# A change to a kernel

A Trainium2 kernel in raw Bass. Each change is traced through the code before it is run; then its result is given, and at the end why.

## The inputs

From the reference program:

~~~python
D_MODEL = 2048
BATCH = 1
SEQ = 512
DEPTH = 2
N_MIXERS = 4
MIX_WIDTH = D_MODEL
GROUP_WIDTH = MIX_WIDTH // N_MIXERS
HEAD_DIM = 128
N_HEADS = GROUP_WIDTH // HEAD_DIM
GLA_DK = HEAD_DIM // 2
GLA_DV = HEAD_DIM
GLA_RANK = 16
GLA_GATE_NORM = 16.0
GLA_CHUNK = 64
SWA_KV_HEADS = N_HEADS // 2
SWA_WINDOW = 128
DIFF_DQK = HEAD_DIM // 2
DIFF_BLOCK = 128
GDN_CONV = 4
GDN_CHUNK = 64
NORM_EPS = 1e-6
PROJ_SIZES = (
    N_HEADS * GLA_DK, N_HEADS * GLA_DK, N_HEADS * GLA_DV, GLA_RANK, GROUP_WIDTH,
    N_HEADS * HEAD_DIM, SWA_KV_HEADS * HEAD_DIM, SWA_KV_HEADS * HEAD_DIM, GROUP_WIDTH,
    N_HEADS * 2 * DIFF_DQK, N_HEADS * 2 * DIFF_DQK, N_HEADS * HEAD_DIM, GROUP_WIDTH,
    3 * GROUP_WIDTH, N_HEADS, N_HEADS, GROUP_WIDTH,
)
PROJ_WIDTH = 7192
kernel_name = "hybrid_parallel_heads_gla_swa_diff_gdn"
_drawn_inputs = setup_inputs
def setup_inputs(seed: int = 0) -> dict:
    key = jax.random.key(seed)
    ks = jax.random.split(key, 20)
    f32 = jnp.float32
    nrm = lambda k, shape: jax.random.normal(k, shape, f32)
    dt = jnp.exp(jax.random.uniform(ks[17], (DEPTH, N_HEADS), f32) * (math.log(0.1) - math.log(0.001)) + math.log(0.001))
    return {
        'x': nrm(ks[0], (BATCH, SEQ, D_MODEL)),
        'norm_g': 1.0 + 0.02 * nrm(ks[1], (DEPTH, D_MODEL)),
        'w_in': nrm(ks[2], (DEPTH, D_MODEL, PROJ_WIDTH)) * D_MODEL ** -0.5,
        'w_out': nrm(ks[3], (DEPTH, MIX_WIDTH, D_MODEL)) * MIX_WIDTH ** -0.5,
        'gla_w_lr2': nrm(ks[4], (DEPTH, GLA_RANK, N_HEADS * GLA_DK)) * GLA_RANK ** -0.5,
        'gla_b_lr2': 0.1 * nrm(ks[5], (DEPTH, N_HEADS * GLA_DK)),
        'gla_norm_g': 1.0 + 0.02 * nrm(ks[6], (DEPTH, GLA_DV)),
        'swa_q_norm_g': 1.0 + 0.02 * nrm(ks[7], (DEPTH, HEAD_DIM)),
        'swa_k_norm_g': 1.0 + 0.02 * nrm(ks[8], (DEPTH, HEAD_DIM)),
        'swa_sinks': nrm(ks[9], (DEPTH, N_HEADS)),
        'diff_q_norm_g': 1.0 + 0.02 * nrm(ks[10], (DEPTH, DIFF_DQK)),
        'diff_k_norm_g': 1.0 + 0.02 * nrm(ks[11], (DEPTH, DIFF_DQK)),
        'diff_lambda': 0.1 * nrm(ks[12], (DEPTH, 4, DIFF_DQK)),
        'diff_subln_g': 1.0 + 0.02 * nrm(ks[13], (DEPTH, HEAD_DIM)),
        'gdn_conv_w': nrm(ks[14], (DEPTH, GDN_CONV, 3 * GROUP_WIDTH)) * GDN_CONV ** -0.5,
        'gdn_A_log': jnp.log(jax.random.uniform(ks[15], (DEPTH, N_HEADS), f32, 1.0, 16.0)),
        'gdn_dt_bias': dt + jnp.log(-jnp.expm1(-dt)),
        'gdn_norm_g': 1.0 + 0.02 * nrm(ks[16], (DEPTH, HEAD_DIM)),
    }
def setup_inputs(seed=0):
    import zlib
    import numpy as np
    out = dict(_drawn_inputs(seed))
    spreads = {}
    factors = {'gla_b_lr2': 3.2,
     'gla_norm_g': 6.782,
     'swa_q_norm_g': 8.0,
     'swa_k_norm_g': 8.0,
     'diff_q_norm_g': 8.0,
     'diff_k_norm_g': 8.0,
     'diff_lambda': 4.35,
     'diff_subln_g': 8.0,
     'gdn_norm_g': 7.168,
     'swa_sinks': 64.0}
    for name, (base, spread) in spreads.items():
        noise = np.random.default_rng([zlib.crc32(name.encode()), seed]).standard_normal(out[name].shape)
        drawn = base * np.exp(spread * noise) if base else spread * noise
        out[name] = __import__('jax').numpy.asarray(drawn.astype(out[name].dtype))
    for name, factor in factors.items():
        out[name] = (out[name] * factor).astype(out[name].dtype)
    return out
~~~

## The kernel

This version passes the check below. Parts that the changes do not touch are left out, as marked.

~~~python
import math
from contextlib import ExitStack
import concourse.bass as bass
import numpy as np
from concourse import mybir
F32 = mybir.dt.float32
F32R = mybir.dt.float32r
U8 = mybir.dt.uint8
ALU = mybir.AluOpType
ACT = mybir.ActivationFunctionType
AX = mybir.AxisListType
P = 128
DEPTH, SEQ, D_MODEL = 2, 512, 2048
TILES = SEQ // P
KT = D_MODEL // P
GW = 512
HEADS, HD, DK = 4, 128, 64
CH = 64
# ... lines 19 to 38 left out
SLOT = dict(dq=4, dk=5, dv=8, dz=3, bz=4, az=5, aq=6, av=7, bq=11, bkv=9, cq=3, ck=11, cv=12, cz=5)
# ... lines 40 to 47 left out
PC = dict(norm=0, y=16, gq_b=32, gk_b=33, gq_c=34, gk_c=35, conv=36)
# ... lines 49 to 54 left out
class Steps:
    def __init__(self, sem, steps, before=0):
        self.sem, self.steps, self.before = sem, steps, before
        self.place = {s: i + 1 for i, s in enumerate(steps)}
        assert len(self.place) == len(steps)
        self.given = 0
    def at(self, layer, step):
        return layer * len(self.steps) + (self.before + self.place[step])
    def before_layer(self, layer):
        return layer * len(self.steps) + self.before
    def one(self, step):
        assert self.steps[self.given % len(self.steps)] == step, (self.steps[self.given % len(self.steps)], step)
        self.given += 1
        return 1
def names(fmt, *ranges):
    out = [""]
    for r in ranges:
        out = [f"{a}{'.' if a else ''}{x}" for a in out for x in r]
    return [fmt + x for x in out] if fmt else out
T = range(TILES)
H = range(HEADS)
# ... lines 76 to 96 left out
def gdn_dve():
    y = "y0 y1 y2 y3".split()
    out = ["0.kn", "1.kn"] + [f"{t}.dx{h}" for t in (0, 1) for h in H]
    for u in TWOS:
# ... lines 101 to 105 left out
        out += [f"{t}.nt{h}" for t in (a, b) for h in H] + [f"{a}.qk", f"{b}.qk", f"u{u}.up", f"u{u}.first"]
        out += [f"u{u}.{x}{i}" for i in SUBST for x in ("row", "part", "sum")]
        out += [f"u{u}.in{i}" for i in range(P // BLK)] + [f"{a}.vn", f"{a}.r"]
        out += [f"{a-1}.{x}" for x in y] if u else [f"{t}.g3" for t in T]
        out += [f"u{u}.xt", f"{b}.vn", f"u{u}.x", f"{a}.qn"]
        out += [f"u{u}.tt1", f"{b}.r", f"{b}.qn"] + ([f"{a}.{x}" for x in "rn0 rn1 rn2 rn qs".split()] if u else []) + [f"{a}.w"]
        out += ([f"{a}.s{h}" for h in range(3)] if u else []) + [f"{a}.s", f"{a}.o"]
        out += [f"{a+2}.dx{h}" for h in H] if u + 1 < len(TWOS) else []
        out += [f"{t}.{x}" for t in (a, b) for x in ("redq", "cq")]
        out += [f"{b}.{x}" for x in "rn0 rn1 rn2 rn qs".split()] + [f"{a}.redo", f"{a}.mo"] + ([f"{a+2}.kn"] if u + 1 < len(TWOS) else []) + [f"{b}.w"]
# ... lines 116 to 127 stand in the diff
        out += ([f"{t-1}.pv"] if t else []) + [f"{t}.{x}" for x in "s0 s1 pt0 pt1".split()]
    return out + [f"{TILES-1}.pv"]
def swa_act():
    return [f"{t}.{x}" for t in T for x in ("gate p0 p1 p2 p3 es" if t else "gate p0 p1 p2 p3 es PT0").split()]
def swa_dve():
    out = []
    for t in T:
        out += [f"{t}.{x}" for x in ("b0 b1 b2 b3" if t == 0 else "b0 b1 b2 b3 cm").split()]
        out += [f"{t}.{x}" for x in "mx mxs nm es g3 den rd".split()]
        out += [f"{t}.{x}" for x in ("PT1 y0 y1 y2 y3" if t == 0 else "PTp PTo y0 y1 y2 y3").split()]
# ... lines 138 to 144 left out
LONG_STAGES = {3: 20, 2: 19}
# ... lines 146 to 161 left out
def dif_dve():
    out = []
    for t in reversed(T):
        redo, y = ([f"{t+1}.redo"], [f"{t+1}.y{h}" for h in H]) if t < TILES - 1 else ([], [])
# ... lines 166 to 176 left out
def hybrid_trunk(nc, x, wstream, wsmall, pcol, prow, wlr, cf, masks, out, rows, hops):
    ctx = ExitStack()
    with ctx:
        def sb(name, shape, dt=F32):
            return ctx.enter_context(nc.sbuf_tensor(name, shape, dt))
        def sem(name):
            return ctx.enter_context(nc.semaphore(name))
# ... lines 184 to 206 left out
        eps_t = sb("eps_t", [P, 1])
        xr = sb("xr", [P, TILES, BLK])
        xr_half = sb("xr_half", [P, TILES])
        def slot(n):
            return slots[:, n - FIRST_SLOT]
# ... lines 212 to 217 left out
        def unit(n, k):
            return slot(n)[:, k].rearrange("p (h c) -> p h c", h=HEADS)
        gen = [general[:, i].rearrange("p (h c) -> p h c", h=HEADS) for i in range(2)]
        ident = cf_sb[:, 0:128]
        upto, after, upto_all, after_all = (cf_sb[:, 128 * i:128 * i + 128] for i in range(1, 5))
# ... lines 223 to 236 left out
        banks = ctx.enter_context(nc.psum_tensor("mix", [P, 4, GW], F32))
        mix = [banks[:, i] for i in range(4)]
        mh = [m.rearrange("p (h c) -> p h c", h=HEADS) for m in mix]
# ... lines 240 to 252 left out
        Y7 = slot(7)[CH:P, 2].rearrange("p (n c) -> p n c", n=8)
# ... lines 254 to 257 left out
        gs = [dict(ss=general[:, 0, 64 * i:64 * i + 8], lnk=general[:, 0, 64 * i + 8:64 * i + 12],
                   rk=general[:, 0, 64 * i + 12:64 * i + 16], irk=general[:, 0, 64 * i + 16:64 * i + 20],
                   nb=general[:, 0, 64 * i + 20:64 * i + 24], cq=general[:, 0, 64 * i + 24:64 * i + 28],
                   redo=general[:, 0, 64 * i + 28:64 * i + 32], mo=general[:, 0, 64 * i + 32:64 * i + 36])
              for i in range(2)]
# ... lines 263 to 272 stand in the diff
        W = dict(QT=slot(QT_SLOT), KT=s6[:, 0:1024].rearrange("p (g n) -> p g n", g=2), GATE=unit(6, 3),
                 SB=s7[:, 0:1024].rearrange("p (h c) -> p h c", h=HEADS),
                 PT=s7[:, 1024:2048].rearrange("p (h c) -> p h c", h=HEADS))
        turned_piece = dict(k0=smT[:, 0:256], k1=smT[:, 256:512])
        RQ = general[:, 0].rearrange("p (g c) -> p g c", c=DK)
        rsc_q = small[:, :, :].rearrange("p t c -> p (t c)")
        f10 = [slot(10)[:, i] for i in range(4)]
        Z = dict(S=((f10[0], f10[1]), (f10[2], f10[3])), WT=(unit(4, 0), unit(4, 1)), OS=unit(4, 2), SQO=unit(4, 3),
# ... lines 281 to 283 left out
                 GATE=unit(13, 0))
        rrow = slot(13)[:, 3]
        ss, rs = stat[:, 0:16], stat[:, 16:32]
        sa, sb2, sc, sd, se = (stat[:, 32 + 4 * i:36 + 4 * i] for i in range(5))
# ... lines 288 to 308 left out
        xres_in, xout = [sem(f"xres_in{n}") for n in T], sem("xout")
# ... lines 310 to 326 left out
        X_ACT = Steps(sem("x_act"), ["hi0", "hi1", "sq0", "sq1"] + [f"{s}{k}" for k in range(2, KT) for s in ("hi", "sq")])
        X_DVE = Steps(sem("x_dve"), [f"lo{k}" for k in range(6)] + ["pair0", "lo6", "g0"] + [f"lo{k}" for k in range(7, 10)] +
                      ["pair1", "four1", "g1", "lo10", "lo11"] + ["pair2"] + [f"lo{k}" for k in range(12, 16)] +
                      ["four2", "g2", "pair3", "four3", "g3"])
        S_PE = Steps(sem("setup_pe"), ["rsum", "small", "dec", "yT"])
        CZ_DVE = Steps(sem("cz_turned"), [f"t{t}" for t in range(TILES - 1, 0, -1)])
        Y_DVE = Steps(sem("y_turned"), [f"{c}{r}{f}" for c in Y_TURNED for r in range(P // BLK) for f in range(P // BLK)])
        BZ_DVE = Steps(sem("bz_turned"), [f"t{t}" for t in T])
        G_ACT = Steps(sem("swa_norm_act"), SWA_NORM_ACT)
        G_DVE = Steps(sem("swa_norm_dve"), SWA_NORM_DVE)
        S_ACT = Steps(sem("setup_act"), ["lnr", "rrow", "half", "eb", "aab", "ea", "la", "A", "L", "LT", "decs"] +
                      [f"yhi{k}" for k in range(3 * HEADS)] + ["yhiA", "yhiB"])
        S_DVE = Steps(sem("setup_dve"), ["smT", "xr", "turned", "ba", "b1", "beta", "nbeta", "av", "sp",
                                                                    "glog", "gA", "zero_tt"] +
                      [f"ylo{k}" for k in range(3 * HEADS)] + ["yloA", "yloB"])
        CONV_DVE = Steps(sem("conv_dve"), [x for c in ("dq", "dk", "dv") for b in range(5)
                                           for x in ([f"{c}{b}{s}" for s in ("t2", "t1", "t0")] if b < 4 else []) +
                                           ([f"{c}{b-1}mul"] if b else [])])
        CONV_ACT = Steps(sem("conv_act"), [x for c in ("dq", "dk", "dv")
                                           for x in [f"{c}{b}t3" for b in range(4)] + [f"{c}{b}" for b in range(4)]])
# ... lines 347 to 355 stand in the diff
        T_DVE = Steps(sem("turned_dve"), names("", T, TURNED))
        Q_ACT = Steps(sem("scaled_act"), [f"q{t}" for t in T])
        N_ACT = Steps(sem("norm_act"), names("", T, NORM_ACT))
        N_DVE = Steps(sem("norm_dve"), names("", T, NORM_DVE))
        back = list(reversed(T))
        C_PE = Steps(sem("dif_pe"), dif_pe())
        C_ACT = Steps(sem("dif_act"), dif_act())
        C_DVE = Steps(sem("dif_dve"), dif_dve())
# ... lines 364 to 397 left out
        def _(pool):
            pool.sem_inc(ws_ready, 1)
            pool.memset(zeros[:, :], 0.0).then_inc(zeros_done, 1)
            def masks():
# ... lines 402 to 405 left out
                pool.tensor_copy(m_upto, upto).then_inc(masks_done, 1)
# ... lines 407 to 445 left out
        def _(pe):
# ... lines 447 to 467 left out
            def project(l, q, kt0, kts, act_kt, turned=False, ahead=None, mixer=None, stages=1, skip=0,
                        spread=1.0, last_of=True):
                slots_n, given = int(spread * 2 * (kts - skip)), 0
                for k in range(kts):
                    if ahead:
                        ahead(k)
                    n = l * LAYER_KTS + kt0 + k
                    if n == 0:
                        first_tile()
                        continue
                    hi, lo = w_hi[:, n // 2 % HI, n % 2], w_lo[:, n % RING]
                    pe.wait_ge(w_ready, l * LAYER_KTS + (kt0 + k + 1))
                    for b in range(4):
                        if k == 0:
                            pe.wait_ge(acc_free, acc_free_value(l, q, b))
                        c = slice(b * P, b * P + P)
                        a = act_kt + k
                        if turned:
                            terms = [(hi[:, c], actT_hi[:, a]), (hi[:, c], actT_lo[:, a]), (lo[:, c], actT_hi[:, a])]
                        else:
                            terms = [(actT_hi[:, a, c], hi), (actT_hi[:, a, c], lo), (actT_lo[:, a, c], hi)]
                        for i, (lhsT, rhs) in enumerate(terms):
                            last = nc.tensor.matmul(acc[b][:, :], lhsT, rhs, start=(k == 0 and i == 0),
                                                    stop=(k == kts - 1 and i == 2))
                        if b == 3:
                            last.then_inc(kt_done, 1)
                        elif k == kts - 1:
                            last.then_inc(acc_ready, 1)
                        if mixer and b % 2 and k >= skip:
                            n = 2 * (k - skip) + b // 2 + 1
                            while given * slots_n < n * stages and given < stages:
                                next(mixer, None)
                                given += 1
                assert not mixer or given == stages
                if mixer and last_of:
                    for _ in mixer:
                        pass
# ... lines 505 to 601 left out
                    if b < TILES - 1:
                        products(b, 1, U["KE"][1], U["W"], "s")
                    products(b, 0, U["QK"][1], U["W"], "o")
                    yield
# ... lines 606 to 612 stand in the diff
                nc.tensor.matmul(mix[1][:, 0:256], smT[:, t * P:t * P + P], wlr_sb[:, :],
                                 start=True, stop=True).then_inc(A_PE.sem, A_PE.one(f"{t}.u"))
                yield
                pe.wait_ge(A_DVE.sem, A_DVE.at(l, f"{t}.gl"))
                for part in ("GH", "GL"):
                    last = nc.tensor.matmul(mix[0][:, 0:256], V["UPTO"], V[part],
                                            start=(part == "GH"), stop=(part == "GL"))
# ... lines 620 to 634 stand in the diff
                        r = slice(CH * j, CH * j + CH)
                        o = slice(DK * (h % 2), DK * (h % 2) + DK)
                        last = nc.tensor.matmul(mh[j][o, h // 2], V["KI"][r, DK * h:DK * h + DK],
# ... lines 638 to 655 stand in the diff
                def values(t):
                    n = min(t, 1) + 1
                    if t:
                        pe.wait_ge(B_DVE.sem, B_DVE.at(l, f"{t}.PTo"))
                    else:
                        pe.wait_ge(B_ACT.sem, B_ACT.at(l, f"{t}.PT0"))
                        pe.wait_ge(B_DVE.sem, B_DVE.at(l, f"{t}.PT1"))
                    for h in H:
                        for m in range(n):
                            last = nc.tensor.matmul(mh[2][:, h], W["PT"][:, h, P * m:P * m + P],
# ... lines 666 to 670 left out
                else:
                    yield
                    pe.wait_ge(A_DVE.sem, A_DVE.at(l, f"{TILES-1}.y3"))
# ... lines 674 to 677 left out
                else:
                    pe.wait_ge(B_DVE.sem, B_DVE.at(l, f"{t-1}.y3"))
# ... lines 680 to 698 left out
            def dif(l, t):
# ... lines 700 to 703 left out
                def long_scores(g):
# ... lines 705 to 708 left out
                    else:
                        pe.wait_ge(B_DVE.sem, B_DVE.at(l, f"{TILES-1}.y3"))
# ... lines 711 to 738 left out
                        last = nc.tensor.transpose(mh[2][:, h], Z["S"][h // 2][0][:, 256 * (h % 2):256 * (h % 2) + P],
                                                   ident)
# ... lines 741 to 781 left out
            def x_sums(l):
                if l == 0:
                    pe.wait_ge(consts_in, 16)
                pe.wait_ge(X_DVE.sem, X_DVE.at(l, "g3"))
                nc.tensor.matmul(mix[1][:, :], ones, sumsq, start=True, stop=True) \
                    .then_inc(S_PE.sem, S_PE.one("rsum"))
            def turn_y(l):
                pe.wait_ge(C_DVE.sem, C_DVE.at(l, "0.y3"))
# ... lines 790 to 792 left out
            for l in range(DEPTH):
# ... lines 794 to 808 left out
                def decay_ready(k, l=l):
                    if k == 8:
                        pe.wait_ge(S_DVE.sem, S_DVE.at(l, "gA"))
                        gl = glog[:, :, :].rearrange("p t h -> p (t h)")
                        for i, w in enumerate((upto_all, after_all, ones)):
                            last = nc.tensor.matmul(mix[3][:, 16 * i:16 * i + 16], w, gl, start=True, stop=True)
                        last = nc.tensor.matmul(mix[2][0:TILES * HEADS, 0:P], gl, upto_all, start=True, stop=True)
                        last.then_inc(S_PE.sem, S_PE.one("dec"))
                project(l, 2, 2 * KT, KT, 0, turned=True, ahead=decay_ready)
                delta = gdn(l)
                project(l, 3, 3 * KT, KT, 0, mixer=delta, stages=GDN_STAGES["dz"], skip=8,
                        last_of=False)
                for t in T:
# ... lines 822 to 828 stand in the diff
                            yield from swa(l, t)
                    project(l, 12 + i, (12 + i) * KT, KT, 0, mixer=both(), stages=(13, 13)[i], skip=(2, 0)[i],
                            spread=(0.95, 0.85)[i])
                for n in T:
                    def y_ready(k, n=n, l=l):
# ... lines 834 to 837 left out
                    project(l, 14 + n, IN_KTS + 12 * n, 12, 0, turned=True, ahead=y_ready, mixer=dif(l, TILES - 1 - n),
                            stages=(LONG_STAGES[3], LONG_STAGES[2], 9, 8)[n], skip=(2 if n == 0 else 0),
                            spread=(1.0, 0.8, 0.8, 0.6)[n])
# ... lines 841 to 846 left out
        def _(act):
            act.sem_inc(acc_free, 4)
            act.sem_inc(xout, 1)
            def take_out(l, c, banks=range(4)):
                q = CHUNKS.index(c)
                for b in banks:
                    wait_acc(act, l, q, b, q * KT + KT - 1)
# ... lines 854 to 856 left out
            def rms(l, St, t, ln, r, src, dst, scale, ready):
                ready()
                nc.scalar.activation(dst, src, ACT.Ln, bias=eps_t[:, :], scale=scale).then_inc(St.sem, St.one(ln))
                act.wait_ge(St.sem, St.at(l, ln))
                nc.scalar.activation(dst, dst, ACT.Exp, scale=-0.5).then_inc(St.sem, St.one(r))
# ... lines 862 to 871 left out
            def x_square(l, k):
                if k >= 8 and k % 4 == 0:
                    act.wait_ge(X_DVE.sem, X_DVE.at(l, f"g{k//4-2}"))
                nc.scalar.activation(sq[:, k % 8], xT[:, k], ACT.Square).then_inc(X_ACT.sem, X_ACT.one(f"sq{k}"))
# ... lines 876 to 879 left out
            def x_scale(l):
# ... lines 881 to 885 left out
                nc.scalar.activation(rrow, rrow, ACT.Exp, scale=-0.5).then_inc(*s("rrow"))
# ... lines 887 to 914 left out
            for l in range(DEPTH):
                act.dma_start(wlr_sb[:, :], wlr[l:l + 1].rearrange("a r n -> (a r) n")).then_inc(wlr_in, 16)
                x_scale(l)
                def conv_gate(c):
# ... lines 919 to 921 left out
                    for b in range(4):
                        act.wait_ge(acc_free, acc_free_after(l, q, b))
                        nc.scalar.activation(slot(CONV[c])[:, b], slot(SLOT[c])[:, b], ACT.Copy,
                                             scale=pcv(l, PC["conv"] + 4 * (4 * q + b) + 3)) \
# ... lines 926 to 940 left out
                    .then_inc(S_ACT.sem, S_ACT.one("eb"))
# ... lines 942 to 967 left out
                def out_scale(t):
# ... lines 969 to 972 left out
                    nc.scalar.activation(mo, mo, ACT.Exp, scale=-0.5).then_inc(D_ACT.sem, D_ACT.one(f"{t}.ro"))
                def gdn():
                    w = lambda st, step: act.wait_ge(st.sem, st.at(l, step))
                    s = lambda step: (D_ACT.sem, D_ACT.one(step))
                    def natural(t):
                        G = gs[t % 2]
                        w(D_DVE, f"{t}.kn")
                        nc.scalar.activation(U["SQ"][:, 4:8], U["KE"][t % 2], ACT.Square).then_inc(*s(f"{t}.sqk"))
                        w(D_DVE, f"{t}.dx3")
                        nc.scalar.activation(U["EX"][t % 2], U["EX"][t % 2], ACT.Exp).then_inc(*s(f"{t}.ex"))
# ... lines 983 to 986 left out
                        nc.scalar.activation(G["rk"], G["lnk"], ACT.Exp, scale=-1.0).then_inc(*s(f"{t}.rk"))
                        nc.scalar.activation(G["irk"], G["lnk"], ACT.Exp, scale=0.5).then_inc(*s(f"{t}.irk"))
                    def q_squares(t):
                        w(D_DVE, f"{t}.qn")
                        nc.scalar.activation(U["QN"][t], U["QN"][t], ACT.Square).then_inc(*s(f"{t}.sqq"))
                    for u in TWOS:
# ... lines 993 to 1009 left out
                        for i in range(GAP):
                            yield
                            if u == 0 and i < TILES:
                                if i == 0:
                                    act.wait_ge(acc_free, acc_free_after(l, CHUNKS.index("dz"), 3))
                                nc.scalar.activation(slot(SLOT["bz"])[:, i], slot(SLOT["dz"])[:, i], ACT.Tanh) \
                                    .then_inc(*s(f"{i}.gate"))
# ... lines 1017 to 1021 left out
                        nc.scalar.activation(Y7, end_pt[CH:P], ACT.Copy).then_inc(*s(f"u{u}.y7"))
                        nc.scalar.activation(two_tt[0:CH, :, 0:CH], end_fin[0:CH], ACT.Copy).then_inc(*s(f"u{u}.tt0"))
# ... lines 1024 to 1026 left out
                        nc.scalar.activation(two_tt[0:CH, :, CH:P], end_pt[0:CH], ACT.Copy).then_inc(*s(f"u{u}.tt2"))
# ... lines 1028 to 1031 left out
                        nc.scalar.activation(U["W"], U["QS"][0], ACT.Square).then_inc(*s(f"{a}.sqo"))
# ... lines 1033 to 1037 left out
                        nc.scalar.activation(U["W"], U["QS"][1], ACT.Square).then_inc(*s(f"{b}.sqo"))
                        yield
                delta = gdn()
                for c, n in GDN_STAGES.items():
                    for _ in range(n - 1):
                        next(delta)
                    if c == "bz":
                        act.wait_ge(D_DVE.sem, D_DVE.at(l, f"{TILES-1}.g3"))
                    if c == "aq":
                        act.wait_ge(D_DVE.sem, D_DVE.at(l, f"{TILES-1}.qk"))
# ... lines 1048 to 1055 left out
                def swa_inverse(c, r, width=HD):
# ... lines 1057 to 1060 left out
                    nc.scalar.activation(r, r, ACT.Exp, scale=-0.5).then_inc(G_ACT.sem, G_ACT.one(f"r{c}"))
                for t in T:
                    w = lambda st, s, t=t: act.wait_ge(st.sem, st.at(l, f"{t}.{s}"))
                    s = lambda step, t=t: (A_ACT.sem, A_ACT.one(f"{t}.{step}"))
                    w(A_PE, "u")
                    nc.scalar.activation(V["T0"], mix[1][:, 0:256], ACT.Abs).then_inc(*s("abs"))
                    w(A_ACT, "abs")
                    nc.scalar.activation(V["T0"], V["T0"], ACT.Exp, scale=-1.0).then_inc(*s("e"))
                    w(A_ACT, "e")
                    nc.scalar.activation(V["T0"], V["T0"], ACT.Ln, bias=1.0).then_inc(*s("l"))
                    w(A_PE, "cum")
                    nc.scalar.activation(V["EB"], mix[0][:, 0:256], ACT.Exp, scale=1.0 / 16).then_inc(*s("eb"))
                    nc.scalar.activation(V["ENB"], mix[0][:, 0:256], ACT.Exp, scale=-1.0 / 16).then_inc(*s("enb"))
                    gz = slot(SLOT["az"])[:, t].rearrange("p (h c) -> p h c", h=HEADS)
# ... lines 1075 to 1089 stand in the diff
                        swa_inverse("k", rsb_k)
                        act.wait_ge(G_DVE.sem, G_DVE.at(l, "tq"))
                        for h in H:
                            nc.scalar.activation(W["QT"][:, h], W["QT"][:, h], ACT.Copy, scale=pcv(l, PC["gq_b"])) \
                                .then_inc(G_ACT.sem, G_ACT.one(f"gq{h}"))
                        act.wait_ge(Y_DVE.sem, Y_DVE.at(l, f"dz{P//BLK-1}{P//BLK-1}"))
                    take_out(l, CHUNKS[8 + t])
                    if CHUNKS[8 + t] == "bq":
                        act.wait_ge(acc_free, acc_free_after(l, CHUNKS.index("bq"), 3))
                        for m in T:
# ... lines 1100 to 1109 left out
                    if CHUNKS[8 + t] == "bkv":
                        act.wait_ge(acc_free, acc_free_after(l, CHUNKS.index("bkv"), 3))
                        act.wait_ge(A_DVE.sem, A_DVE.at(l, f"{t}.ki"))
# ... lines 1113 to 1115 left out
                def y_hi(k):
                    act.wait_ge(kt_done, kt_value(l, IN_KTS - KT + k))
# ... lines 1118 to 1126 left out
                def squares(t):
# ... lines 1128 to 1130 left out
                    nc.scalar.activation(general[:, 0], slot(SLOT["ck"])[:, t], ACT.Square).then_inc(*s("ck"))
# ... lines 1132 to 1149 left out
                def scaled_q(t):
                    act.wait_ge(hop_q, 64 * (TILES * l + t + 1))
                    nc.scalar.activation(slot(SLOT["cq"])[:, t].rearrange("p (h b c) -> p h b c", h=HEADS, c=BLK),
                                         ws[:, :].rearrange("p (b h c) -> p h b c", h=HEADS, c=BLK), ACT.Copy,
                                         scale=pcv(l, PC["gq_c"])).then_inc(Q_ACT.sem, Q_ACT.one(f"q{t}"))
                act.wait_ge(acc_free, acc_free_after(l, CHUNKS.index("ck"), 3))
                act.wait_ge(A_DVE.sem, A_DVE.at(l, f"{TILES-1}.y3"))
                squares(0)
                inverses(0)
                for t in T:
                    w = lambda st, s, t=t: act.wait_ge(st.sem, st.at(l, f"{t}.{s}"))
                    s = lambda step, t=t: (B_ACT.sem, B_ACT.one(f"{t}.{step}"))
                    if t:
                        act.wait_ge(B_DVE.sem, B_DVE.at(l, f"{t-1}.g3"))
                    nc.scalar.activation(W["GATE"], slot(SLOT["bz"])[:, t].rearrange("p (h c) -> p h c", h=HEADS),
                                         ACT.Tanh).then_inc(*s("gate"))
# ... lines 1166 to 1181 left out
                    nc.scalar.activation(sd, sd, ACT.Exp).then_inc(*s("es"))
# ... lines 1183 to 1216 left out
                for t in back:
# ... lines 1218 to 1242 left out
                    if t == 0:
# ... lines 1244 to 1246 left out
                        nc.scalar.activation(actT_hi[:, 3 * HEADS:KT, P:SEQ], Z["YT"], ACT.Copy,
                                             scale=pcv(l, PC["y"] + 3 * HEADS)) \
# ... lines 1249 to 1273 left out
        def _(dve):
# ... lines 1275 to 1329 left out
            def gate(St, l, t, Zs, tmp):
# ... lines 1331 to 1352 left out
            for l in range(DEPTH):
# ... lines 1354 to 1426 left out
                dve.wait_ge(S_ACT.sem, S_ACT.at(l, "eb"))
# ... lines 1428 to 1471 left out
                def gdn_out(t):
                    gz = slot(SLOT["dz"])[:, t].rearrange("p (h c) -> p h c", h=HEADS)
# ... lines 1474 to 1530 left out
                            dve.scalar_tensor_tensor(U["S"][:, h], U["S"][:, h], decs[:, 2, t, h:h + 1], mh[1][:, h],
                                                     ALU.mult, ALU.add).then_inc(*gi(f"{t}.{('s0', 's1', 's2', 's')[h]}"))
                    else:
                        dve.tensor_copy(U["S"], mh[1]).then_inc(*gi(f"{t}.s"))
                def outputs(t):
                    gw(D_PE, f"{t}.o")
                    if t:
                        gw(D_DVE, f"{t}.qs")
                        dve.tensor_tensor(U["QS"][t % 2], mh[0], U["QS"][t % 2], ALU.add).then_inc(*gi(f"{t}.o"))
                    else:
                        dve.tensor_copy(U["QS"][0], mh[0]).then_inc(*gi(f"{t}.o"))
# ... lines 1542 to 1567 left out
                for u in TWOS:
# ... lines 1569 to 1589 left out
                    dve.tensor_copy(XT2, mh[1]).then_inc(*gi(f"u{u}.xt"))
# ... lines 1591 to 1598 left out
                    dve.tensor_copy(two_tt[CH:P, :, CH:P], end_fin[CH:P]).then_inc(*gi(f"u{u}.tt1"))
# ... lines 1600 to 1624 left out
                dve.wait_ge(D_DVE.sem, D_DVE.at(l, f"{TILES-1}.y3"))
                dve.memset(V["S"][:, 0], 0.0).then_inc(A_DVE.sem, A_DVE.one("zero_s"))
                dve.memset(V["AT"], 0.0).then_inc(A_DVE.sem, A_DVE.one("zero_a"))
                dve.tensor_copy(V["UPTO"], upto).then_inc(A_DVE.sem, A_DVE.one("upto"))
# ... lines 1629 to 1657 left out
                def dif_queries():
                    dve.wait_ge(G_ACT.sem, G_ACT.at(l, "rc"))
                    q = slot(SLOT["cq"]).rearrange("p t (g c) -> p (t g) c", c=DK)
                    dve.tensor_tensor(q, q, cols(rsc_q, n=DK), ALU.mult).then_inc(G_DVE.sem, G_DVE.one("nc"))
# ... lines 1662 to 1667 left out
                def turn_bz(t, rows):
                    dve.wait_ge(B_DVE.sem, B_DVE.at(l, f"{t}.y3"))
# ... lines 1670 to 1677 left out
                def turn_blocks(c, rows):
                    src = slot(SLOT[c]).rearrange("p t (h c) -> p t h c", h=HEADS)
                    dst = slot(Y_TURNED[c]).rearrange("p h (t c) -> p t h c", t=TILES)
                    for r in rows:
                        rs_ = slice(BLK * r, BLK * r + BLK)
                        for f in range(P // BLK):
# ... lines 1684 to 1689 stand in the diff
                    q, k = slot(SLOT["aq"])[:, t, 0:256], slot(SLOT["aq"])[:, t, 256:512]
                    w(A_ACT, "l")
                    dve.scalar_tensor_tensor(V["G"], mix[1][:, 0:256], 0.0, V["T0"], ALU.min, ALU.subtract) \
                        .then_inc(*s("g"))
                    w(A_DVE, "g")
                    dve.tensor_copy(V["GH"], V["G"]).then_inc(*s("gh"))
                    w(A_DVE, "gh")
                    dve.tensor_tensor(V["GL"], V["G"], V["GH"].bitcast(F32), ALU.subtract).then_inc(*s("gl"))
                    w(A_ACT, "enb")
                    if t == 0:
                        dve.wait_ge(acc_free, acc_free_after(l, CHUNKS.index("av"), 3))
                    dve.scalar_tensor_tensor(V["QD"], V["EB"], DK ** -0.5, q, ALU.mult, ALU.mult).then_inc(*s("qd"))
# ... lines 1702 to 1708 stand in the diff
                            dve.transpose(turned[cs, :, rows], both[rows, :, cs]).then_inc(*s(f"qk{r}{c}"))
                    grown = V["EB"].rearrange("p (q c) -> p q c", q=2)
                    for j in range(2):
                        for c in QUADS:
                            rows, cs = slice(CH * j + BLK, CH * j + CH), slice(BLK * c, BLK * c + BLK)
                            dve.transpose(V["EBT"][cs, j], grown[rows, :, cs]).then_inc(*s(f"d{j}{c}"))
                    w(A_PE, "a")
                    for i in range(2):
                        plain()
                        dve.copy_predicated(V["AT"][:, i::2], heads(m_upto)[:, 0:2], mh[3 - i][:, i::2]) \
# ... lines 1719 to 1724 stand in the diff
                            w(A_DVE, "s01")
                        dve.tensor_tensor(new, mh[j][:, 0:2], old, ALU.add).then_inc(*s(f"u{j}"))
                        w(A_DVE, f"u{j}")
# ... lines 1728 to 1742 stand in the diff
                        dve.reduce_sum(rsb_q, W["QT"].rearrange("p t (h c) -> p (t h) c", h=HEADS), AX.X) \
                            .then_inc(G_DVE.sem, G_DVE.one("redq"))
                    elif t == 1:
                        swa_queries()
                    elif t == 2:
                        swa_keys()
                        dve.wait_ge(G_ACT.sem, G_ACT.at(l, f"sc{TILES-1}"))
                        dve.reduce_sum(rsc_q, slot(SLOT["bq"]).rearrange("p t (g c) -> p (t g) c", c=DK), AX.X) \
# ... lines 1751 to 1760 left out
                def sums(t):
                    s = lambda step: (N_DVE.sem, N_DVE.one(f"{t}.{step}"))
                    dve.wait_ge(N_ACT.sem, N_ACT.at(l, f"{t}.ck"))
                    dve.reduce_sum(ss[:, 0:8], RQ, AX.X).then_inc(*s("redc"))
                def normalise(t):
# ... lines 1766 to 1768 left out
                    dve.tensor_tensor(v, v, cols(rs[:, 0:8], n=DK), ALU.mult).then_inc(*s("ck"))
# ... lines 1770 to 1782 left out
                for t in T:
# ... lines 1784 to 1799 left out
                    dve.reduce_max(sa, W["SB"][:, :, 0:P], AX.X).then_inc(*s("mx"))
                    w(B_DVE, "mx")
                    dve.tensor_tensor(sa, sa, prow_all[:, l, PR["sink"]:PR["sink"] + 4], ALU.max).then_inc(*s("mxs"))
                    w(B_DVE, "mxs")
                    dve.tensor_scalar(sb2, sa, -1.0, None, ALU.mult).then_inc(*s("nm"))
# ... lines 1805 to 1808 left out
                    gz = slot(SLOT["bz"])[:, t].rearrange("p (h c) -> p h c", h=HEADS)
# ... lines 1810 to 1818 left out
                    if t:
                        turned = banks[:, 0:2].rearrange("p b (h c) -> p (b h) c", h=2)[:, :, 0:P]
                        dve.tensor_tensor(W["PT"][:, :, 0:P], turned, heads(after_all), ALU.mult).then_inc(*s("PTp"))
                        dve.tensor_tensor(W["PT"][:, :, P:2 * P], turned, heads(upto_all), ALU.mult).then_inc(*s("PTo"))
# ... lines 1823 to 1837 left out
                def turn_cz(t):
                    dve.wait_ge(C_DVE.sem, C_DVE.at(l, f"{t}.y3"))
# ... lines 1840 to 1863 left out
                    dve.reduce_sum(ss[:, 0:4], Z["SQO"], AX.X).then_inc(C_DVE.sem, C_DVE.one(f"{t}.redo"))
                def dif_out(t):
                    gz = slot(SLOT["cz"])[:, t].rearrange("p (h c) -> p h c", h=HEADS)
# ... lines 1867 to 1871 left out
                for t in back:
# ... lines 1873 to 1880 left out
                                dve.scalar_tensor_tensor(Z["S"][g][m][:, 256 * i:256 * i + n],
                                                         dist[:, 384 - P * t:384 - P * t + n], -SLOPES_C[h],
                                                         mix[2 * g + m][:, 256 * i:256 * i + n], ALU.mult, ALU.add) \
# ... lines 1884 to 1898 left out
                            dve.scalar_tensor_tensor(Z["S"][g][0][:, c], Z["S"][g][1][:, c], stat[:, 24 + h:25 + h],
                                                     Z["S"][g][0][:, c], ALU.mult, ALU.add).then_inc(*s(f"w{h}"))
# ... lines 1901 to 1926 left out
                    def long_weights(h):
                        S = [a[:, h, 0:n] for a in Z["LONG_S"]]
# ... lines 1929 to 1938 left out
                    for h in H if t >= TWO_HEADS else ():
                        S = [a[:, h] for a in Z["LONG_S"]]
# ... lines 1941 to 1956 left out
                    gz = slot(SLOT["cz"])[:, t].rearrange("p (h c) -> p h c", h=HEADS)
# ... lines 1958 to 2056 left out
~~~

## The check

Each version is built for the chip and then run in the instruction-level simulator with its race detector on. The run must end, and the outputs must be finite and agree with the reference within bounds. A version can fail by a data race, a semaphore race, a deadlock, NaN or inf, wrong values, a read of memory that it has not written, or a refusal by the build. The simulator fills memory that was never written with NaN and refuses most reads of bytes that still belong to an earlier tile.

## Change 1, to the kernel above

~~~diff
--- before.py
+++ after.py
@@ -116,12 +116,26 @@
         out += [f"{a}.{x}" for x in y] + ([f"{b}.s{x}" for x in ("0", "1", "2", "")] if b < TILES - 1 else [])
         out += [f"{b}.o"] + ([f"{b+2}.dx{h}" for h in H] + [f"{b+2}.kn"] if u + 1 < len(TWOS) else [])
     return out + [f"{TILES-1}.{x}" for x in ["redo", "mo"] + y]
-GLA_PE = "u cum a us o".split()
-GLA_ACT = "abs e l eb enb gate sqo0 sqo1 lno ro".split()
 QUADS = range(P // BLK)
-GLA_DVE = ("g gh gl qd ki".split() + [f"qk{r}{c}" for r in QUADS for c in QUADS] +
-           [f"d{j}{c}" for j in range(2) for c in QUADS] +
-           "at0 at1 u0 s00 s01 u1 s10 s11 g3 redo y0 y1 y2 y3".split())
+def gla_pe():
+    out = []
+    for t in T:
+        out += [f"{t}.u", f"{t}.cum"] + ([f"{t-1}.o"] if t else []) + [f"{t}.a", f"{t}.us"]
+    return out + [f"{TILES-1}.o"]
+def gla_act():
+    out = []
+    for t in T:
+        out += [f"{t}.{x}" for x in "abs e l eb enb gate".split()]
+        out += [f"{m}.{x}" for m in ([t - 1] if t else []) + ([t] if t == TILES - 1 else []) for x in "sqo0 sqo1 lno ro".split()]
+    return out
+def gla_dve():
+    out = []
+    for t in T:
+        out += [f"{t}.{x}" for x in "g gh gl qd ki".split() + [f"qk{r}{c}" for r in QUADS for c in QUADS]]
+        out += [f"{t}.d{j}{c}" for j in range(2) for c in QUADS] + [f"{t}.at0", f"{t}.at1"] + ([f"{t-1}.redo"] if t else [])
+        out += [f"{t}.{x}" for x in "u0 s00 s01 u1 s10 s11".split()] + ([f"{t-1}.y{h}" for h in H] if t else [])
+        out += [f"{t}.g3"]
+    return out + [f"{TILES-1}.{x}" for x in "redo y0 y1 y2 y3".split()]
 def swa_pe():
     out = []
     for t in T:
@@ -263,10 +277,10 @@
         s12 = slot(12).rearrange("p a b -> p (a b)")
         s13 = slot(13).rearrange("p a b -> p (a b)")
         V = dict(T0=s12[:, 128:384], G=s12[:, 384:640], EB=s12[:, 640:896],
-                 ENB=s12[:, 896:1152], EBT=s12[:, 0:128].rearrange("p (j q c) -> p j q c", j=2, q=2),
+                 ENB=s13[:, 512:768], EBT=s12[:, 0:128].rearrange("p (j q c) -> p j q c", j=2, q=2),
                  QD=s13[:, 0:256], KI=s13[:, 256:512],
                  GH=halves[:, 0:256], GL=halves[:, 256:512], UPTO=halves[:, 512:640],
-                 QKT=s12[:, 1536:2048], GATE=unit(13, 3), SQO=gen[1], AT=gen[0],
+                 QKT=(s12[:, 1536:2048], s12[:, 1024:1536]), GATE=unit(13, 3), SQO=gen[1], AT=gen[0],
                  S=s13[:, 768:1536].rearrange("p (s p2 c) -> p s p2 c", s=3, p2=2))
         s6 = slot(6).rearrange("p a b -> p (a b)")
         s7 = slot(7).rearrange("p a b -> p (a b)")
@@ -347,9 +361,9 @@
         D_PE = Steps(sem("gdn_pe"), gdn_pe())
         D_ACT = Steps(sem("gdn_act"), gdn_act())
         D_DVE = Steps(sem("gdn_dve"), gdn_dve())
-        A_PE = Steps(sem("gla_pe"), names("", T, GLA_PE))
-        A_ACT = Steps(sem("gla_act"), names("", T, GLA_ACT))
-        A_DVE = Steps(sem("gla_dve"), ["zero_s", "zero_a", "upto"] + names("", T, GLA_DVE))
+        A_PE = Steps(sem("gla_pe"), gla_pe())
+        A_ACT = Steps(sem("gla_act"), gla_act())
+        A_DVE = Steps(sem("gla_dve"), ["zero_s", "zero_a", "upto"] + gla_dve())
         B_PE = Steps(sem("swa_pe"), swa_pe())
         B_ACT = Steps(sem("swa_act"), swa_act())
         B_DVE = Steps(sem("swa_dve"), swa_dve())
@@ -606,7 +620,7 @@
             def gla(l, t):
                 yield
                 if t:
-                    pe.wait_ge(A_DVE.sem, A_DVE.at(l, f"{t-1}.y3"))
+                    pe.wait_ge(A_DVE.sem, A_DVE.at(l, f"{t-1}.u1"))
                 else:
                     pe.wait_ge(D_DVE.sem, D_DVE.at(l, f"{TILES-1}.y3"))
                 pe.wait_ge(wlr_in, l * 16 + 16)
@@ -620,15 +634,26 @@
                 last.then_inc(A_PE.sem, A_PE.one(f"{t}.cum"))
                 yield
                 yield
+                def from_state(t):
+                    pe.wait_ge(A_DVE.sem, A_DVE.at(l, f"{t}.s11"))
+                    for h in H:
+                        b, p = slice(DK * (h % 2), DK * (h % 2) + DK), h // 2
+                        for j in range(2):
+                            r = slice(CH * j, CH * j + CH)
+                            last = nc.tensor.matmul(mh[3 - h % 2][r, h ^ 1], V["QKT"][t % 2][b, P * p + CH * j:P * p + CH * j + CH],
+                                                    V["S"][b, (2 * t + j) % 3, p], start=False, stop=h > 1)
+                    last.then_inc(A_PE.sem, A_PE.one(f"{t}.o"))
                 pe.wait_ge(A_DVE.sem, A_DVE.at(l, f"{t}.qk33"))
                 plain()
+                if t:
+                    from_state(t - 1)
                 for p in range(2):
                     for j in range(2):
                         for i in range(2):
                             r, c = slice(CH * j, CH * j + CH), slice(P * p + CH * j, P * p + CH * j + CH)
                             b, h = slice(DK * i, DK * i + DK), 2 * p + i
-                            last = nc.tensor.matmul(mh[3 - i][r, h, r], V["QKT"][b, 256 + c.start:256 + c.stop],
-                                                    V["QKT"][b, c], start=True, stop=True)
+                            last = nc.tensor.matmul(mh[3 - i][r, h, r], V["QKT"][t % 2][b, 256 + c.start:256 + c.stop],
+                                                    V["QKT"][t % 2][b, c], start=True, stop=True)
                 last.then_inc(A_PE.sem, A_PE.one(f"{t}.a"))
                 for h in H:
                     for j in range(2):
@@ -638,18 +663,15 @@
                                                 slot(SLOT["av"])[r, t, HD * h:HD * h + HD], start=True, stop=True)
                 last.then_inc(A_PE.sem, A_PE.one(f"{t}.us"))
                 yield
-                pe.wait_ge(A_DVE.sem, A_DVE.at(l, f"{t}.s11"))
+                yield
+                pe.wait_ge(A_DVE.sem, A_DVE.at(l, f"{t}.at1"))
+                if t:
+                    pe.wait_ge(A_DVE.sem, A_DVE.at(l, f"{t-1}.y3"))
                 for h in H:
-                    nc.tensor.matmul(mh[3 if h % 2 else 1][:, h], V["AT"][:, h],
+                    nc.tensor.matmul(mh[3 - h % 2][:, h ^ 1], V["AT"][:, h],
                                      slot(SLOT["av"])[:, t, HD * h:HD * h + HD], start=h < 2, stop=False)
-                for h in H:
-                    b, p = slice(DK * (h % 2), DK * (h % 2) + DK), h // 2
-                    o = mh[3 if h % 2 else 1]
-                    for j in range(2):
-                        r = slice(CH * j, CH * j + CH)
-                        last = nc.tensor.matmul(o[r, h], V["QKT"][b, P * p + CH * j:P * p + CH * j + CH],
-                                                V["S"][b, (2 * t + j) % 3, p], start=False, stop=h > 1)
-                last.then_inc(A_PE.sem, A_PE.one(f"{t}.o"))
+                if t == TILES - 1:
+                    from_state(t)
                 yield
             def swa(l, t):
                 kv = slot(SLOT["bkv"])
@@ -822,7 +844,7 @@
                     project(l, 4 + t, (4 + t) * KT, KT, 0, mixer=delta, stages=GDN_STAGES[CHUNKS[4 + t]],
                             last_of=t == TILES - 1)
                 for t in T:
-                    project(l, 8 + t, (8 + t) * KT, KT, 0, mixer=gla(l, t), stages=6, skip=1, spread=0.75)
+                    project(l, 8 + t, (8 + t) * KT, KT, 0, mixer=gla(l, t), stages=7, skip=1, spread=0.87)
                 for i in range(2):
                     def both(l=l, i=i):
                         for t in (2 * i, 2 * i + 1):
@@ -1075,15 +1097,16 @@
                     nc.scalar.activation(V["GATE"], gz, ACT.Tanh).then_inc(*s("gate"))
                     if t == TILES - 1:
                         swa_inverse("c", rsc_q, DK)
-                    w(A_PE, "o")
-                    for i in range(2):
-                        nc.scalar.activation(V["SQO"][:, i::2], mh[1 + 2 * i][:, i::2], ACT.Square) \
-                            .then_inc(*s(f"sqo{i}"))
-                    w(A_DVE, "redo")
-                    nc.scalar.activation(sa, ss[:, 0:4], ACT.Ln, bias=eps_t[:, :], scale=1.0 / HD) \
-                        .then_inc(*s("lno"))
-                    w(A_ACT, "lno")
-                    nc.scalar.activation(sa, sa, ACT.Exp, scale=-0.5).then_inc(*s("ro"))
+                    for m in ([t - 1] if t else []) + ([t] if t == TILES - 1 else []):
+                        act.wait_ge(A_PE.sem, A_PE.at(l, f"{m}.o"))
+                        for i in range(2):
+                            nc.scalar.activation(V["SQO"][:, i::2], mh[3 - i][:, 1 - i::2], ACT.Square) \
+                                .then_inc(A_ACT.sem, A_ACT.one(f"{m}.sqo{i}"))
+                        act.wait_ge(A_DVE.sem, A_DVE.at(l, f"{m}.redo"))
+                        nc.scalar.activation(sa, ss[:, 0:4], ACT.Ln, bias=eps_t[:, :], scale=1.0 / HD) \
+                            .then_inc(A_ACT.sem, A_ACT.one(f"{m}.lno"))
+                        act.wait_ge(A_ACT.sem, A_ACT.at(l, f"{m}.lno"))
+                        nc.scalar.activation(sa, sa, ACT.Exp, scale=-0.5).then_inc(A_ACT.sem, A_ACT.one(f"{m}.ro"))
                     if CHUNKS[8 + t] == "bkv":
                         swa_inverse("q", rsb_q)
                     if CHUNKS[8 + t] == "cq":
@@ -1684,6 +1707,16 @@
                             fs = slice(BLK * f, BLK * f + BLK)
                             dve.transpose(dst[fs, :, :, rs_], src[rs_, :, :, fs]) \
                                 .then_inc(Y_DVE.sem, Y_DVE.one(f"{c}{r}{f}"))
+                def output_sums(t):
+                    dve.wait_ge(A_ACT.sem, A_ACT.at(l, f"{t}.sqo1"))
+                    dve.reduce_sum(ss[:, 0:4], V["SQO"], AX.X).then_inc(A_DVE.sem, A_DVE.one(f"{t}.redo"))
+                def outputs(t):
+                    gz = slot(SLOT["az"])[:, t].rearrange("p (h c) -> p h c", h=HEADS)
+                    dve.wait_ge(A_ACT.sem, A_ACT.at(l, f"{t}.ro"))
+                    dve.wait_ge(A_DVE.sem, A_DVE.at(l, f"{t}.g3"))
+                    for h in H:
+                        dve.scalar_tensor_tensor(gz[:, h], mh[3 - h % 2][:, h ^ 1], sa[:, h:h + 1], gz[:, h],
+                                                 ALU.mult, ALU.mult).then_inc(A_DVE.sem, A_DVE.one(f"{t}.y{h}"))
                 for t in T:
                     w = lambda st, s, t=t: dve.wait_ge(st.sem, st.at(l, f"{t}.{s}"))
                     s = lambda step, t=t: (A_DVE.sem, A_DVE.one(f"{t}.{step}"))
@@ -1702,7 +1735,7 @@
                     dve.tensor_tensor(V["KI"], V["ENB"], k, ALU.mult).then_inc(*s("ki"))
                     w(A_DVE, "ki")
                     both = s13[:, 0:512].rearrange("p (n c) -> p n c", n=4)
-                    turned = V["QKT"].rearrange("p (n c) -> p n c", n=4)
+                    turned = V["QKT"][t % 2].rearrange("p (n c) -> p n c", n=4)
                     for r in QUADS:
                         for c in QUADS:
                             rows, cs = slice(BLK * r, BLK * r + BLK), slice(BLK * c, BLK * c + BLK)
@@ -1719,6 +1752,8 @@
                             .then_inc(*s(f"at{i}"))
                     w(A_PE, "us")
                     w(A_DVE, "at1")
+                    if t:
+                        output_sums(t - 1)
                     for j in range(2):
                         old, new = V["S"][:, (2 * t + j) % 3], V["S"][:, (2 * t + j + 1) % 3]
                         if j:
@@ -1728,15 +1763,13 @@
                         for p in range(2):
                             dve.tensor_scalar(new[:, p], new[:, p], V["EBT"][:, j, p, BLK - 1:BLK], None,
                                               ALU.mult).then_inc(*s(f"s{j}{p}"))
+                    if t:
+                        outputs(t - 1)
                     gz = slot(SLOT["az"])[:, t].rearrange("p (h c) -> p h c", h=HEADS)
                     gate(A_DVE, l, t, gz, V["GATE"])
-                    w(A_ACT, "sqo1")
-                    dve.reduce_sum(ss[:, 0:4], V["SQO"], AX.X).then_inc(*s("redo"))
-                    w(A_ACT, "ro")
-                    w(A_DVE, "g3")
-                    for h in H:
-                        dve.scalar_tensor_tensor(gz[:, h], mh[3 if h % 2 else 1][:, h], sa[:, h:h + 1], gz[:, h],
-                                                 ALU.mult, ALU.mult).then_inc(*s(f"y{h}"))
+                    if t == TILES - 1:
+                        output_sums(t)
+                        outputs(t)
                     if t == 0:
                         turn_blocks("dz", range(P // BLK))
                         dve.wait_ge(G_ACT.sem, G_ACT.at(l, f"sq{TILES-1}"))
~~~

### Trace

1. Hunks in order.
- Step lists: `gla_pe`, `gla_act`, `gla_dve` replace the fixed lists; `o`, `sqo/lno/ro`, `redo`, `y` of tile t-1 move into trip t.
- `V`: `ENB` moves to `s13[:, 512:768]`; `QKT` becomes the pair `s12[1536:2048]`, `s12[1024:1536]`.
- `A_PE`, `A_ACT`, `A_DVE` take the new lists.
- PE `gla`: the opening wait goes from `{t-1}.y3` to `{t-1}.u1`.
- PE: `from_state(t-1)` is issued before the `a` matmuls, into `mh[3-h%2][r, h^1]`, `start=False`.
- PE: the AT·V matmuls go to `mh[3-h%2][:, h^1]` after `at1` and `{t-1}.y3`; one more `yield`.
- `project`: `stages=7`, `spread=0.87`.
- ACT: squares and scale are for tile m; the squares read `mh[3-i][:, 1-i::2]`.
- DVE: `output_sums`, `outputs`, `QKT[t % 2]`.

2. Step order and counts. PE gives `t.u, t.cum, (t-1).o, t.a, t.us`, then `3.o`; the list matches. ACT gives `gate`, then m = t-1, and at t=3 also m = 3; the list matches. DVE gives `at1, (t-1).redo, u0..s11, (t-1).y0-3, g3`, then `3.redo, 3.y`; the list matches, with the body of `gate` left out. Yields in `gla`: opening, after `u`, two after `cum`, two after `us`, last: 7. `slots_n = int(0.87*2*15) = 26`, n reaches 30, and `6*26 < 30*7`, so `given` reaches 7 and the assert holds.

3. Layout. In s12: EBT 0:128, T0 128:384, G 384:640, EB 640:896, QKT[1] 1024:1536, QKT[0] 1536:2048. In s13: QD 0:256, KI 256:512, ENB 512:768, S 768:1536, GATE 1536:2048. No two overlap. The other users of slot 13 at 512:768 are partly left out. QKT[t%2] is written by `t.qk..` before `from_state(t)`, which waits on the later `t.s11`. QKT[0] is rewritten at t=2 behind `w(A_ACT,"l")`, which follows `2.u`. On PE `2.u` comes after `from_state(0)`, and the Trainium skill, "TensorE: Matmul & The Clock Gate", states that matmuls start and end in program order. That closes it.

4. Columns in PSUM. `a` writes `mh[3-i][r, h, r]`: bank 3 slots 0, 2; bank 2 slots 1, 3. The output goes to bank 3 slots 1, 3 (h = 0, 2) and bank 2 slots 0, 2 (h = 1, 3). The columns are disjoint. ACT at i=0 reads `mh[3][:, 1::2]` into heads 0, 2; at i=1 it reads `mh[2][:, 0::2]` into heads 1, 3. The mapping is consistent.

5. Written-bits. Trip t ends with AT·V: h=0 starts bank 3, h=1 starts bank 2, and h=2, 3 overwrite columns whose bits were cleared. The next PE writes to banks 2, 3 are `from_state(t)` in trip t+1; `u` and `cum` use banks 1, 0. So the accumulation lands before the `start=True` of `a`. The Trainium skill, "PSUM — Partial Sum Buffer", states that such a start clears bits and leaves data, so the sums survive for the readers. At t=3 `from_state(3)` directly follows AT·V. The values hold.

6. Banks 2, 3 in trip t=1: do two engines meet? PE order:
`from_state(0)` ending `.then_inc(... "0.o")`, then directly
`nc.tensor.matmul(mh[3 - i][r, h, r], ..., start=True, stop=True)` eight times, then `1.a`.
ACT, after `1.gate`:
`act.wait_ge(A_PE.sem, A_PE.at(l, "0.o"))`, value 5 in layer 0 (0.u=1, 0.cum=2, 0.a=3, 0.us=4 would give 5 next; the list continues 1.u=5, 1.cum=6, 0.o=7, 1.a=8). Corrected: ACT waits for 7, and the `a` matmuls signal 8.
ACT then reads `mh[3][:, 1::2]` and `mh[2][:, 0::2]` on all 128 partitions. The `a` matmuls write banks 3 and 2 on rows 0:64 and 64:128, all four quadrants. PE has no wait between `0.o` and these matmuls. ACT does not wait on 8. ACT's earlier work in the trip does not help: `1.gate` follows only `1.cum`. So `0.sqo0` and `0.sqo1` are unordered against the `1.a` writes in the same bank and quadrant. ACT is idle at that wait, because PE is held by `1.qk33`, which comes well after `enb`, so the two start together. The same PSUM page states that two engines on one bank × quadrant collide even at disjoint columns.

7. Same trip, ACT against DVE. DVE `w(A_PE,"a")`, then `copy_predicated(..., mh[3-i][:, i::2])` for `1.at0`, `1.at1` reads banks 3, 2. Its wait on `0.sqo1` comes only in `output_sums(0)`, after `at1`. ACT's squares of those banks wait on nothing from DVE past `qk33`. This is a second unordered pair, read against read, which the collision rule includes. The body of `plain()` is not printed; it takes no step argument. In the passing code `sqo` followed `t.o`, which followed `t.s11` and so `at1`, and the next `a` followed `{t}.y3`; the second order is gone. The pattern repeats at t=2, 3.

8. Remaining accesses to banks 2, 3. `outputs(t-1)` on DVE follows `w(A_PE,"us")`, so `a` is complete. AT·V of tile t waits on `t.at1` and `{t-1}.y3`, which follows `ro` and so `sqo1`. Tile t+1's `a` follows `qk33` of t+1, later on DVE than `{t-1}.y3`. Ordered.

9. The weakened opening wait. `t.u` writes bank 1, last read by `{t-1}.u1`; `cum` writes bank 0, read by `{t-1}.u0`, and waits on `t.gl`. Both covered. T0, EB, ENB are rewritten by ACT after `t.u` or `t.cum`, both behind `{t-1}.u1`, which follows `g`, `qd`, `ki` and the `d` transposes on DVE. GATE: ACT `t.gate` follows `t.cum`, which follows `t.gl`, later on DVE than `{t-1}.g3`; the body of `gate` is left out.

10. State ring. `from_state(0)` reads S slots 0, 1. Trip 1 writes slot 0 (`u0`, (2+0+1)%3) and slot 1 (`u1`), both after `w(A_PE,"us")` of tile 1, which follows `0.o` on PE. At t=3 the slots read are 0, 1 after `3.s11`. Closed by those waits.

11. SQO, `ss`, `sa`. At t=3, `3.sqo0` rewrites SQO after ACT waited on `2.redo`. `3.lno` rewrites `sa` after `3.redo`, which follows `3.o`, which follows AT·V(3) and its wait on `2.y3`. AT is rewritten by `t.at0` after `t.a`, later on PE than AT·V(t-1).

12. Cycles. `1.a` needs `qk33` and `0.s11`; `0.redo` needs `0.sqo1`, which needs `0.o`; `0.y` needs `0.ro`, which needs `0.redo`; AT·V(1) needs `0.y3`. Each points backwards. The `take_out` of the previous chunk precedes trip t on ACT. No cycle shows in the printed lines.

13. Weighing. Counts, layout, bits and values close. What stays open is steps 6 and 7: at layer 0, t=1, ACT's `0.sqo0/1` reads of banks 3 and 2 are ordered neither against PE's `1.a` writes nor against DVE's `1.at0/1` reads. The missing order holds on every schedule; the addresses are disjoint, so the finding rests on the bank × quadrant rule. The forecast is a PSUM bank conflict reported as a data race.

Verdict before the run: it fails with a data race (chance of passing: 14 in 100).

### Result

The version failed with a data race.

~~~text
PsumBankConflict: PSUM bank conflict (core 0): Activation READ(mix) and the earlier PE WRITE(mix) both use PSUM bank 7, partitions 0-31, and nothing orders them: the earlier instruction is PE instruction #2131 and engine Activation is only synchronized with PE instructions through #2126.
Prior Instruction I-5343 :  PE Matmult out=[dt.float32@mix_set+1792:[[2048, 64], [1, 64]]] in=[dt.float32@slots_set+19584:[[22528, 64], [1, 64]], dt.float32@slots_set+19840:[[22528, 64], [1, 64]]] start_tensor_calc=True stop_tensor_calc=True tile_size=(64, 64) tile_position=(0, 0) 
Current Instruction I-12292 : ACT Activation wait:S[gla_pe]>=7 out=[dt.float32@general_set+512:[[1024, 128], [256, 2], [1, 128]]] in=[dt.float32@mix_set+1664:[[2048, 128], [256, 2], [1, 128]], 0, 1, 0] func=ActivationFunctionType.Square  update:S[gla_act]++1
~~~

## Trying a fix

Step 6 found this fault. In trip 1 ACT's `0.sqo0` waits for `gla_pe` 7, which is `0.o` (PE #2126), while PE #2131 is a `start=True` matmul of `1.a` in bank 7, `mix[3]`. A repair can hold `a` until `{t-1}.sqo1`; placed there, it also orders step 7's pair.

~~~diff
--- before.py
+++ after.py
@@ -648,4 +648,5 @@
                 if t:
                     from_state(t - 1)
+                    pe.wait_ge(A_ACT.sem, A_ACT.at(l, f"{t-1}.sqo1"))
                 for p in range(2):
                     for j in range(2):
~~~

PE now writes `a` only after ACT has read both banks, and DVE's `at0` and `at1` follow through their wait on `a`. The squares need `{t-1}.o` and `t.cum`, both issued before the new wait, so no cycle shows. The step lists are unchanged. What remains is the left-out users of slot 13 at 512:768, where `ENB` moved, and the tight order of `take_out` on ACT; both look covered by earlier waits. Chance of passing: 82 in 100.

The patched version passed the check.

The run confirms the wait on `{t-1}.sqo1`; the patched version was not run on a chip. It cures the fault: `a` and, through it, `at0` and `at1` follow the squares. It gives up the overlap of the squares with `a` and with `us`; `us` touches only `mix[0]` and `mix[1]` and could be issued ahead of the wait, with `gla_pe` reordered. The forecast's remarks on slot 13 and `take_out` rested on left-out lines.

## Why change 1 failed

The deciding rule comes from the Trainium skill, "PSUM — Partial Sum Buffer": two engines collide on one bank × quadrant even at disjoint columns.

Before the change, the next tile's `a` stood behind `{t-1}.y3`, which followed the squares.

A chip's results would be harmed where the accesses overlap in time: by that page, status 1004 and wrong reads (not run).

The trace in hindsight. The forecast was right. Step 6 decided it, and its finding holds. One slip stands in step 6: "value 5 in layer 0" is false; `0.o` is 7, corrected there. Its "the two start together" was a timing guess that the finding did not need. The message settles step 13's doubt that disjoint columns count as a conflict. Step 7 left open the unprinted `plain()`; its pair was not reported, and the patched version orders it. Steps 2, 3 and 9 rested partly on left-out lines (`gate`, users of slot 13); the patched version keeps those parts and passed.

To carry over. When a change defers one tile's PSUM result into spare columns of a bank that the next tile also uses, list every access by another engine, read or write, to that bank × quadrant that the reader's semaphore wait does not cover, and check that the reader waits past it or that it waits for the reader. Disjoint columns do not separate two engines.
